# A change to a kernel

A Trainium2 kernel in raw Bass. Each change is traced through the code before it is run; then its result is given, and at the end why.

## The inputs

From the reference program:

~~~python
D_MODEL = 1024
BATCH = 1
SEQ = 128
DEPTH = 1
DEC_BATCH = 1
DEC_SEQ = 512
PAST_LEN = 128
GRID_W = 64
CONV_W = 512
CONV_K = 3
RET_HEADS = 4
RET_DK = 128
RET_DV = 128
RET_W = RET_HEADS * RET_DV
MIX_W = CONV_W + RET_W
IN_COLS = 3 * CONV_W + 2 * RET_HEADS * RET_DK + 2 * RET_W
CHUNK = 128
N_GROUPS = 4
EXPERTS_PER_GROUP = 8
N_EXPERTS = N_GROUPS * EXPERTS_PER_GROUP
TOP_K_INNER = 2
D_EXPERT = 256
ROPE_BASE = 10000.0
EPS = 1e-6
kernel_name = "hybrid_conv_retention_hmoe_diffusion_step"
_drawn_inputs = setup_inputs
def setup_inputs(seed: int = 0) -> dict:
    key = jax.random.key(seed)
    ks = jax.random.split(key, 24)
    f32 = jnp.float32
    nrm = lambda k, shape, s: jax.random.normal(k, shape, f32) * s
    base_decay = jnp.linspace(math.log(1.0 / 32.0), math.log(1.0 / 512.0), RET_HEADS, dtype=f32)
    st_shape = (DEC_BATCH, DEPTH, RET_HEADS, RET_DK, RET_DV)
    return {
        "x_prompt": nrm(ks[0], (BATCH, SEQ, D_MODEL), 1.0),
        "x_sample": nrm(ks[1], (DEC_BATCH, DEC_SEQ, D_MODEL), 1.0),
        "state_ret_fwd": nrm(ks[2], st_shape, 0.5),
        "state_ret_bwd": nrm(ks[3], st_shape, 0.5),
        "c": nrm(ks[4], (DEC_BATCH, D_MODEL), 1.0),
        "c_ctx": nrm(ks[5], (D_MODEL,), 1.0),
        "norm_mix_g": 1.0 + nrm(ks[6], (DEPTH, D_MODEL), 0.02),
        "norm_ffn_g": 1.0 + nrm(ks[7], (DEPTH, D_MODEL), 0.02),
        "w_ada": nrm(ks[8], (DEPTH, D_MODEL, 6 * D_MODEL), 0.5 * D_MODEL ** -0.5),
        "b_ada": nrm(ks[9], (DEPTH, 6 * D_MODEL), 0.02),
        "w_in": nrm(ks[10], (DEPTH, D_MODEL, IN_COLS), D_MODEL ** -0.5),
        "conv_w": nrm(ks[11], (DEPTH, CONV_K, CONV_W), CONV_K ** -0.5),
        "ret_decay_fwd": base_decay[None, :] + nrm(ks[12], (DEPTH, RET_HEADS), 0.01),
        "ret_decay_bwd": base_decay[None, :] + nrm(ks[13], (DEPTH, RET_HEADS), 0.01),
        "w_out": nrm(ks[14], (DEPTH, MIX_W, D_MODEL), MIX_W ** -0.5),
        "w_router_group": nrm(ks[15], (DEPTH, D_MODEL, N_GROUPS), D_MODEL ** -0.5),
        "b_router_group": nrm(ks[16], (DEPTH, N_GROUPS), 0.01),
        "w_router_expert": nrm(ks[17], (DEPTH, D_MODEL, N_EXPERTS), D_MODEL ** -0.5),
        "b_router_expert": nrm(ks[18], (DEPTH, N_EXPERTS), 0.01),
        "w_gate_e": nrm(ks[19], (DEPTH, N_EXPERTS, D_MODEL, D_EXPERT), D_MODEL ** -0.5),
        "w_up_e": nrm(ks[20], (DEPTH, N_EXPERTS, D_MODEL, D_EXPERT), D_MODEL ** -0.5),
        "w_down_e": nrm(ks[21], (DEPTH, N_EXPERTS, D_EXPERT, D_MODEL), D_EXPERT ** -0.5),
        "final_norm_g": 1.0 + nrm(ks[22], (D_MODEL,), 0.02),
    }
def setup_inputs(seed=0):
    import zlib
    import numpy as np
    out = dict(_drawn_inputs(seed))
    spreads = {}
    factors = {'state_ret_fwd': 3.157,
     'state_ret_bwd': 3.066,
     'norm_ffn_g': 4.75,
     'b_router_group': 8.0,
     'b_router_expert': 8.0,
     'final_norm_g': 2.825}
    for name, (base, spread) in spreads.items():
        noise = np.random.default_rng([zlib.crc32(name.encode()), seed]).standard_normal(out[name].shape)
        drawn = base * np.exp(spread * noise) if base else spread * noise
        out[name] = __import__('jax').numpy.asarray(drawn.astype(out[name].dtype))
    for name, factor in factors.items():
        out[name] = (out[name] * factor).astype(out[name].dtype)
    return out
~~~

## The kernel

This version passes the check below. Parts that the changes do not touch are left out, as marked.

~~~python
from contextlib import ExitStack
import numpy as np
import concourse.bass as bass
from concourse import mybir
P = 128
D = 1024
KT = D // P
NT = 5
TOK = NT * P
LAT = TOK - P
GRID_W = 64
CB = 4
# ... lines 13 to 16 left out
EXPERTS = 32
# ... lines 18 to 20 left out
BLK = 64
OVB = 22
MAX_SPLIT = TOK // BLK - 1
PAIRS = EXPERTS // 2
EPS = 1e-6
RING = 4
NSLOT = 5
SLOT = KT * 2 * DE + 2 * D
ADA_FIRST = 4
ADA_ALL = 12
N_IN = 7
IN_ORDER = (1, 2, 0, 3, 4, 5, 6)
FIRST_EXPERT_ITEM = ADA_ALL + N_IN + 2
ADA_ORDER = (0, 2, 1, 3)
X_PARTS = (slice(0, 1), slice(1, 3), slice(3, 5))
MOD_TURNS = ((4, 5), (6,), (7,), (8,), (9,))
LATE_MODS = (10, 11)
FAR = 65536
QUARTER = SL // 4
PIECE = KT * QUARTER
PIECES = 4 * N_IN
CONV_PIECES = 12
UNITS = 6
HALF_K = KT // 2
HALF_TOK = TOK // 2
SLOTS = (3, None, 1, 2) + (0, 1, 2, 0, 1, 2, 0) + (1, 2, 0, 3, 1, 2, 0, 3) + (1, 2)
E_SLOTS = (1, 2, 0, 4, 3)
CHOICE = (640, 1280)
RANK = 256
BEFORE = 1920
BOTH = 1440
RANKED = 808
F32 = mybir.dt.float32
F32R = mybir.dt.float32r
I32 = mybir.dt.int32
ALU = mybir.AluOpType
ACT = mybir.ActivationFunctionType
X = mybir.AxisListType.X
CONSTS = {}
def const_table():
    i = np.arange(P, dtype=np.float64)
    parts = {}
    parts["ident"] = np.eye(P)
    parts["before"] = (i[:, None] < i[None, :]) * 1.0
    parts["ones"] = np.ones((P, 1))
    parts["sel_pair"] = np.stack([i % 32 == 0, i % 32 == 1], 1) * 1.0
    bias = np.zeros((P, ADA_ALL, 32))
    for s in range(ADA_ALL):
        bias[s, s, 0:2] = 1.0
    parts["sel_bias"] = bias.reshape(P, -1)
    parts["k_pos"] = np.stack([P - 1 - i, i], 1)
    bc = lambda row: np.repeat(np.asarray(row, np.float64).reshape(1, -1), P, 0)
    parts["desc_group"] = bc(GROUPS - np.arange(GROUPS))
    parts["desc_inner"] = bc(PER_GROUP - np.arange(PER_GROUP))
# ... lines 75 to 81 stand in the diff
    early["fwd_gap"] = np.maximum(i[None, :] - i[:, None], 0)
    early["bwd_gap"] = np.maximum(i[:, None] - i[None, :], 0)
    early["fwd_on"] = (i[None, :] >= i[:, None]) * 1.0
    early["bwd_on"] = (i[:, None] >= i[None, :]) * 1.0
    early["q_pos_f"] = bc(i + 1)
    early["q_pos_b"] = bc(P - i)
    pos = np.arange(LAT)
    pairs = DH // 4
    freqs = (10000.0 ** (-(np.arange(pairs, dtype=np.float32) * 2.0 / (DH // 2)))).astype(np.float32)
    ang = np.concatenate([(pos // GRID_W).astype(np.float32)[:, None] * freqs,
                          (pos % GRID_W).astype(np.float32)[:, None] * freqs], -1)
    cos, sin = np.cos(ang.astype(np.float64)), np.sin(ang.astype(np.float64))
    c2 = np.repeat(cos, 2, 1)
    s2 = np.stack([-sin, sin], -1).reshape(LAT, DH)
    chunked = lambda a: a.reshape(LAT // P, P, DH).transpose(1, 0, 2).reshape(P, -1)
    rope = np.concatenate([chunked(c2), chunked(s2)], 1)
    at = 0
    for name, a in parts.items():
        CONSTS[name] = (at, at + a.shape[1])
        at += a.shape[1]
    at = 0
    for name, a in early.items():
        CONSTS[name] = (at, at + a.shape[1])
        at += a.shape[1]
    pack = lambda d: np.ascontiguousarray(np.concatenate(list(d.values()), 1).astype(np.float32))
    return pack(parts), pack(early), np.ascontiguousarray(rope.astype(np.float32))
def layer(nc, a, y_prompt, y_sample, new_f, new_b):
    kept_w = a["c_kept"].shape[1]
    early_w = a["c_early"].shape[1]
    xn2_rows = nc.dram_tensor("expert_in_rows", (TOK, D), F32, kind="Internal").ap()
    mod_rows = nc.dram_tensor("mod_rows", (4, 2, D), F32, kind="Internal").ap()
    half_rows = nc.dram_tensor("expert_out_rows", (2 * 2 * TOK, SL), F32, kind="Internal").ap()
    y_rows = half_rows.rearrange("(r h) n -> r (h n)", h=2)
    with ExitStack() as ctx:
        def sb(name, shape, dt=F32):
            return ctx.enter_context(nc.sbuf_tensor(name, shape, dt))
        def sem(name):
            return ctx.enter_context(nc.semaphore(name))
        bank = [ctx.enter_context(nc.psum_tensor(f"bank{b}", [P, SL], F32)) for b in range(8)]
        def offset_of(words):
            return nc.sbuf_base - 4 * words
        def over_it(name, words, offset):
            return nc.alloc_sbuf_tensor_at(name, [P, words], F32R, offset=offset)
        ring = sb("ring", [P, RING, SLOT])
        slot3 = offset_of(SLOT)
        w_hi = [over_it(f"w_hi{b}", PIECE, slot3 + 8 * PIECE * b) for b in range(2)]
        w_lo = [over_it(f"w_lo{b}", PIECE, slot3 + 8 * PIECE * b + 4 * PIECE) for b in range(2)]
        x = sb("x", [P, NT, D])
        xn_lo = over_it("xn_lo", KT * TOK, offset_of(NT * D))[:, :].rearrange("p (k t) -> p k t", k=KT)
        kept = sb("kept", [P, kept_w])
        cs = sb("cs", [P, KT, 32])
# ... lines 133 to 144 left out
        tail = [ring[:, s, KT * SL:SLOT] for s in range(RING)]
# ... lines 146 to 199 left out
        def hit(t, j):
            n = 2 * t + j
            return modsum[:, BLK * n:BLK * n + BLK] if n < 8 else b_ada_all[:, BLK * (n - 8):BLK * (n - 8) + BLK]
# ... lines 203 to 205 left out
        hit_ov = arena_b[:, 3328:3328 + 2 * NT * BLK].rearrange("p (n s) -> p n s", n=2 * NT)
        tagged_ov = arena_b[:, 3328 + 2 * NT * BLK:3328 + 2 * NT * (BLK + OVB)].rearrange("p (n b) -> p n b", n=2 * NT)
# ... lines 208 to 229 left out
        ring_in = [sem(f"ring_in{s}") for s in range(NSLOT)]
        down_in = [sem(f"down_in{s}") for s in range(NSLOT)]
# ... lines 232 to 237 left out
        mod_mm, mod_ev, modrow_mm, modcol_mm, modrow_ev, mod_out = (sem(n) for n in (
            "mod_mm", "mod_ev", "modrow_mm", "modcol_mm", "modrow_ev", "mod_out0"))
# ... lines 240 to 258 left out
        wout_mm, x1_ready = sem("wout_mm"), sem("x1_ready")
        ssq2_done, ms2_done, root2_done, xn2_ready, xn2T_mm, xn2T_ev, rt_mm, lg_ready = (sem(n) for n in (
            "ssq2_done", "ms2_done", "root2_done", "xn2_ready", "xn2T_mm", "xn2T_ev", "rt_mm", "lg_ready"))
        exp_in, exp_out, chosen, rank_mm, placed, routed, xs_out = (sem(n) for n in (
            "exp_in", "exp_out", "chosen", "rank_mm", "placed", "routed", "xs_out"))
# ... lines 264 to 266 left out
        xe_in = [sem("xe_in0"), sem("xe_in1")]
        xe_mm, xe_ready, gu_mm, silu_done, hid_done, ht_mm, ht_ready, down_mm, y_ev = (sem(n) for n in (
            "xe_mm", "xe_ready", "gu_mm", "silu_done", "hid_done", "ht_mm", "ht_ready", "down_mm", "y_ev"))
# ... lines 270 to 276 left out
        step = sem("dve_step")
# ... lines 278 to 282 left out
        assert len(items) == FIRST_EXPERT_ITEM
# ... lines 284 to 298 left out
        early_uses = [SLOTS.count(s) for s in range(NSLOT)]
        e_slot = E_SLOTS
# ... lines 301 to 311 left out
        def used_up(eng, piece):
            if piece < CONV_PIECES:
                eng.wait_ge(proj_mm, piece + 1)
            elif piece % 4 == 3:
# ... lines 316 to 325 left out
        def expert_slot(s):
            return ring[:, s, :] if s < RING else arena_ab[:, 0:SLOT]
# ... lines 328 to 333 left out
        def released(eng, slot, item):
            before = [n for n in range(item) if SLOTS[n] == slot]
            if not before:
                return
            kind, s = items[before[-1]]
            if slot == 3 and len(before) == 1:
                eng.wait_ge(proj_mm, proj_groups(N_IN))
            elif kind == "ada":
                eng.wait_ge(mod_mm, s + 1)
            elif kind == "in":
                eng.wait_ge(w_lo_ready, 4 * (s + 1) + 3)
            else:
                eng.wait_ge(wout_mm, 2 * NT - 1 + s)
        block = ctx.enter_context(nc.Block())
        @block.sync
        def _(sp):
            sp.dma_start(cvec[:, 0, :], a["c_ctx"].rearrange("(p k) -> p k", k=KT)).then_inc(c_in, 16)
            sp.dma_start(cvec[:, 1, :], a["c"][0].rearrange("(p k) -> p k", k=KT)).then_inc(c_in, 16)
            sp.dma_start(x[:, 0, :], a["x_prompt"][0]).then_inc(x_in[0], 16)
            sp.dma_start(kept[:, :], a["c_kept"]).then_inc(kept_in, 16)
            latent = a["x_sample"][0].rearrange("(t p) n -> p t n", p=P)
            sp.dma_start(x[:, 1:3, :], latent[:, 0:2, :]).then_inc(x_in[1], 16)
            sp.dma_start(x[:, 3:5, :], latent[:, 2:4, :]).then_inc(x_in[2], 16)
            sp.dma_start(b_ada, a["b_ada"].rearrange("a (s n) -> (a s) n", n=SL)).then_inc(b_ada_in, 16)
            def gate_up_weights(s, gate_src, up_src):
                sp.dma_start(w_gate(s), gate_src).then_inc(ring_in[s], 16)
                sp.dma_start(w_up(s), up_src).then_inc(ring_in[s], 16)
            def down_weights(s, down_src):
                sp.dma_start(w_down(s), down_src).then_inc(down_in[s], 16)
            for n in (0, 1, ADA_FIRST, 2, 3):
                if n == ADA_FIRST:
                    lo = SL * IN_ORDER[0]
                    sp.dma_start(wide(n)[:, 0:HALF_K, :], win_v[:, 0:HALF_K, lo:lo + SL]).then_inc(first_in, 16)
                else:
                    lo = SL * ADA_ORDER[n]
                    sp.dma_start(wide(n), ada_v[:, :, lo:lo + SL]).then_inc(ada_second_in if n == 1 else ring_in[slot_of(n)], 16)
            lo = SL * IN_ORDER[0]
            sp.dma_start(wide(ADA_FIRST)[:, HALF_K:KT, :], win_v[:, HALF_K:KT, lo:lo + SL]).then_inc(ring_in[slot_of(ADA_FIRST)], 16)
            sp.dma_start(early, a["c_early"]).then_inc(decay_in, 16)
            for n, (kind, s) in enumerate(items):
                if n <= ADA_FIRST:
                    continue
                released(sp, slot_of(n), n)
                if kind == "ada":
                    src = ada_v[:, :, SL * s:SL * s + SL]
                elif kind == "in":
                    src = win_v[:, :, SL * IN_ORDER[s]:SL * IN_ORDER[s] + SL]
                else:
                    src = wout_v[:, :, SL * s:SL * s + SL]
                sp.dma_start(wide(n), src).then_inc(ring_in[slot_of(n)], 16)
            sp.wait_ge(new_out, 32)
            for c in range(3):
                sp.wait_ge(mod_out[c], 16)
                sp.wait_ge(rows_in[c], 32 if c == 3 else 16)
# ... lines 388 to 409 stand in the diff
                with sp.Fori(0, count) as m:
                    for j in range(2):
                        sp.wait_ge(down_mm, m * 2 + (EXPERTS - 1 + j))
                        who = sp.value_load(ov_tab[0:1, bass.ds(m * 2 + j, 1)], min_val=0, max_val=EXPERTS - 1)
                        ex = bass.ds(who, 1)
                        gate_up_weights(e_slot[j], gv[ex].rearrange("e p k n -> (e p) k n"),
                                        uv[ex].rearrange("e p k n -> (e p) k n"))
                        down_weights(e_slot[j], dv[ex].rearrange("e p h n -> (e p) h n"))
            sp.wait_ge(y_out[0], count * 16 + 8 * EXPERTS)
            sp.wait_ge(y_out[1], count * 16 + 8 * EXPERTS)
            sp.sem_inc(y_all, 1)
            for t in range(NT):
                for j in range(2):
                    sp.dma_start(got[:, t, j, :], y_rows[j * TOK + P * t:j * TOK + P * t + P, :]).then_inc(got_in[t], 16)
            for t in range(NT):
                sp.wait_ge(out_ready, t + 1)
                dst = y_prompt[0] if t == 0 else y_sample[0, P * (t - 1):P * t, :]
                sp.dma_start(dst, outb[:, t % 2, :]).then_inc(stored[t % 2], 16)
            sp.wait_ge(stored[0], 16 * 3)
            sp.wait_ge(stored[1], 16 * 2)
        @block.gpsimd
        def _(pool):
            pool.dma_start(mix_cols[:, :], a["mix_cols"]).then_inc(g_mix_in, 16)
            for h in range(UNITS):
                pool.wait_ge(w_hi_ready, h + 1)
                pool.tensor_tensor(unit_part(w_lo, h), unit_source(h), unit_part(w_hi, h), ALU.subtract).then_inc(w_lo_ready, 1)
            for p_ in range(PIECES):
                if p_ >= 3:
                    pool.wait_ge(w_hi_ready, p_ + 4)
                    w = wide(ADA_FIRST + p_ // 4)
                    pool.tensor_tensor(as_piece(w_lo[p_ % 2], p_), piece_of(w, p_), as_piece(w_hi[p_ % 2], p_),
                                       ALU.subtract).then_inc(w_lo_ready, 1)
                if p_ == 4:
                    pool.dma_start(tail[1][:, 0:1024], a["c_rope"]).then_inc(small_in, 16)
                    for tap in range(3):
                        pool.dma_start(conv_w[:, tap, :], a["conv_w"][0, tap].rearrange("(m p) -> p m", p=P),
                                       allow_slow_non_contiguous=True).then_inc(small_in, 16)
                if p_ == 5:
                    pool.dma_start(w_router[:, :, 0:GROUPS],
                                   a["w_router_group"][0].rearrange("(p k) n -> p k n", k=KT)).then_inc(small_in, 16)
                    pool.dma_start(w_router[:, :, GROUPS:],
                                   a["w_router_expert"][0].rearrange("(p k) n -> p k n", k=KT)).then_inc(small_in, 16)
                    pool.dma_start(b_router[:, 0:GROUPS], a["b_router_group"].partition_broadcast(P)).then_inc(small_in, 16)
                    pool.dma_start(b_router[:, GROUPS:], a["b_router_expert"].partition_broadcast(P)).then_inc(small_in, 16)
                if p_ == 6:
                    pool.dma_start(sbk[:, 3, :].rearrange("p (h n) -> p h n", h=HEADS),
                                   a["state_ret_bwd"][0, 0].rearrange("h d e -> d h e")).then_inc(state_in, 16)
                    pool.dma_start(sfw.rearrange("p (h n) -> p h n", h=HEADS),
                                   a["state_ret_fwd"][0, 0].rearrange("h d e -> d h e")).then_inc(state_in, 16)
            pool.wait_ge(st_ready, 5)
# ... lines 460 to 465 left out
            def rows_back(c):
                if c == 3:
                    for half in range(2):
                        pool.dma_start(second_gate[BLK * half:BLK * half + BLK, :, :],
                                       mod_rows[c][:, SL * half:SL * half + SL].partition_broadcast(BLK)).then_inc(rows_in[c], 16)
# ... lines 471 to 484 left out
            for t in range(NT):
                pool.wait_ge(xn2_ready, t + 1)
                pool.dma_start(xn2_rows[P * t:P * t + P, :], xn2[t]).then_inc(xs_out, 16)
            def gather_rows(p_, column):
                pool.indirect_dma_start(xe[:, p_, :], None, xn2_rows, bass.IndirectOffsetOnAxis(ap=column, axis=0),
                                        bounds_check=TOK - 1, oob_is_err=False).then_inc(xe_in[p_], 16)
            pool.wait_ge(xs_out, 16 * NT)
# ... lines 492 to 494 left out
            def result_rows_out(n, p_, column):
                pool.wait_ge(y_ev, n + 1)
                pool.indirect_dma_start(half_rows, bass.IndirectOffsetOnAxis(ap=column, axis=0), ysb[:, p_, :], None,
# ... lines 498 to 524 left out
        def _(act):
# ... lines 526 to 577 left out
            def projected(n):
# ... lines 579 to 585 left out
                elif s == 1:
                    ins = act.activation(kk[:, t, :], src, ACT.Copy, scale=float(DH) ** -0.5)
                elif s == 2:
# ... lines 589 to 592 left out
            for p_ in range(PIECES):
# ... lines 594 to 599 left out
                elif p_ >= 3 and p_ + 2 < PIECES:
# ... lines 601 to 638 left out
            def mod_sum(s):
                n = s - ADA_FIRST
                act.wait_ge(mod_mm, s + 1)
                if n >= 1:
                    act.wait_ge(modrow_mm, n)
# ... lines 644 to 647 left out
            def late_mod_row(n):
                act.wait_ge(modrow_mm, LATE_MODS[n] - ADA_FIRST + 1)
                act.activation(late_row[96:98, n, :], bank[3][96:98, :], ACT.Copy).then_inc(modrow_ev, 1)
            def mod_row(s):
                n = s - ADA_FIRST
                c = n // 2
                act.wait_ge(modrow_mm, n + 1)
# ... lines 655 to 673 left out
            for t in range(NT):
                act.wait_ge(x1_ready, 2 * t + 2)
# ... lines 676 to 684 left out
                for half in range(2):
                    act.wait_ge(xn2T_mm, 2 * t + half + 1)
# ... lines 687 to 693 left out
            def silu(n, p_):
                act.wait_ge(gu_mm, n + 1)
                act.activation(sgate[BLK:2 * BLK, p_, :], bank[2 + p_][0:BLK, 0:DE], ACT.Silu).then_inc(silu_done, 1)
            def hidden_evacuate(n, p_):
                act.wait_ge(ht_mm, n + 1)
                act.activation(hidT[:, p_, :, :], bank[4 + p_][:, 0:2 * BLK].rearrange("p (c s) -> p c s", c=2),
# ... lines 700 to 726 left out
        def _(pe):
# ... lines 728 to 867 left out
            def mod_row(s):
# ... lines 869 to 872 left out
                pe.matmul(bank[7][32 * c:32 * c + 2, :], k("sel_pair"), modsum[:, :], start=True, stop=True).then_inc(modrow_mm, 1)
# ... lines 874 to 908 left out
            def project(t, half):
# ... lines 910 to 912 left out
                if n >= 4:
                    pe.wait_ge(x1_ready, n - 3)
# ... lines 915 to 918 left out
                last.then_inc(wout_mm, 1)
            def router_T(t):
                pe.wait_ge(xn2_ready, t + 1)
                for kt in range(KT):
# ... lines 923 to 925 left out
                    if kt % 4 == 3:
                        last.then_inc(xn2T_mm, 1)
            def router(t):
                pe.wait_ge(xn2T_ev, 2 * t + 2)
                if t >= 1:
                    pe.wait_ge(lg_ready, t)
                for kt in range(KT):
                    last = pe.matmul(bank[6][:, 0:GROUPS + EXPERTS], xn2T[:, t % 2, kt, :], w_router[:, kt, :],
                                     start=(kt == 0), stop=(kt == KT - 1))
                last.then_inc(rt_mm, 1)
            def ranks(t):
                pe.wait_ge(chosen, t + 1)
                if t >= 1:
                    pe.wait_ge(placed, t)
                both = rt[:, BOTH + EXPERTS * (t % 2):BOTH + EXPERTS * (t % 2) + EXPERTS]
                pe.matmul(bank[7][:, 0:32], k("before"), both, start=True, stop=True)
                pe.matmul(bank[7][:, 32:64], k("ones").broadcast_to([P, P]), both, start=True, stop=True).then_inc(rank_mm, 1)
            def slots(t):
                pe.wait_ge(placed, t + 1)
                cols = slice(64 + PAIRS * t, 64 + PAIRS * t + PAIRS)
                for j in range(2):
                    mine = tagged(t, j).rearrange("p (e two) -> p two e", two=2)
                    for half in range(2):
                        last = pe.matmul(bank[7][BLK * half:BLK * half + BLK, cols], hit(t, j), mine[:, half, :],
                                         start=(j == 0), stop=(j == 1))
                last.then_inc(slot_mm, 1)
            pe.wait_ge(small_in, 16 * 8)
            for t in range(NT):
                project(t, 0)
                if t >= 1:
                    router_T(t - 1)
                if t == NT - 1:
                    router(t - 1)
                project(t, 1)
                if 1 <= t < NT - 1:
                    router(t - 1)
                if t >= 3:
                    slots(t - 3)
                if t >= 2:
                    ranks(t - 2)
            def late_mod(n):
                s = LATE_MODS[n]
                if n == 0:
                    pe.wait_ge(x1_ready, 2 * (NT - 1))
                    pe.wait_ge(b_late_in, 16)
                pe.wait_ge(mod_ev, s)
                landed(pe, N_IN + s)
                w = wide(N_IN + s)
                pe.matmul(bank[2][0:32, :], k("sel_bias")[0:2, 32 * n:32 * n + 32], b_late, start=True, stop=False)
                for kt in range(KT):
                    j = kt % 4
                    last = pe.matmul(bank[2][32 * j:32 * j + 32, :], cs[:, kt, :], w[:, kt, :],
                                     start=(0 < kt < 4), stop=(kt >= 4))
                last.then_inc(mod_mm, 1)
            def late_mod_row(n):
                s = LATE_MODS[n]
                pe.wait_ge(mod_ev, s + 1)
                pe.wait_ge(modrow_ev, s - ADA_FIRST)
                pe.matmul(bank[3][96:98, :], k("sel_pair"), late_sum[n], start=True, stop=True).then_inc(modrow_mm, 1)
            late_mod(0)
# ... lines 986 to 995 stand in the diff
            def out_table():
                pe.wait_ge(tags_ready, 1)
                for t in range(NT):
                    cols = slice(2 * EXPERTS * min(t, 1), 2 * EXPERTS * min(t, 1) + 2 * EXPERTS)
                    for j in range(2):
                        for half in range(2):
# ... lines 1002 to 1008 stand in the diff
                    if kt % 4 == 3:
                        last.then_inc(xe_mm, 1)
            def gate_up(s, p_, pair, hid_before=None):
                for kt in range(KT):
                    lhs = xeT[:, pair, kt, BLK * p_:BLK * p_ + BLK]
                    pe.matmul(bank[2 + p_][0:BLK, 0:DE], lhs, w_gate(s)[:, kt, :], start=(kt == 0), stop=(kt == KT - 1))
                    if hid_before is not None and kt == KT - 1:
                        pe.wait_ge(hid_done, hid_before)
                    last = pe.matmul(bank[2 + p_][BLK:2 * BLK, 0:DE], lhs, w_up(s)[:, kt, :],
                                     start=(kt == 0), stop=(kt == KT - 1))
                last.then_inc(gu_mm, 1)
            def hidden_T(p_):
                for c in range(2):
                    last = pe.transpose(bank[4 + p_][:, BLK * c:BLK * c + BLK], hid[0:BLK, p_, P * c:P * c + P],
                                        ident[0:BLK, 0:BLK])
                last.then_inc(ht_mm, 1)
            def down(s, p_, hid_next=None):
                for c in range(2):
                    for half in range(2):
                        if hid_next is not None and c == 1 and half == 1:
                            pe.wait_ge(hid_done, hid_next)
                        last = pe.matmul(bank[6 + p_][BLK * half:BLK * half + BLK, :], hidT[:, p_, c, :],
                                         w_down(s)[:, c, SL * half:SL * half + SL], start=(c == 0), stop=(c == 1))
                last.then_inc(down_mm, 1)
            pe.wait_ge(xe_in[0], 16)
            rows_T(0, range(KT))
            def finish(n):
                pe.wait_ge(ht_ready, n + 1)
                if n == 0:
                    pe.wait_ge(row_out_ready, 1)
                if n >= 2:
                    pe.wait_ge(y_ev, n - 1)
                s = e_slot[n % NSLOT]
                pe.wait_ge(down_in[s], 16 * (n // NSLOT + 1))
                down(s, n % 2)
            for n in range(EXPERTS):
                s, p_, pair = e_slot[n % NSLOT], n % 2, (n // 2) % 2
                pe.wait_ge(ring_in[s], 16 * early_uses[s] + 32 * (n // NSLOT + 1))
                pe.wait_ge(xe_ready, 2 * (n // 2) + 2)
# ... lines 1048 to 1053 stand in the diff
                if n // 2 + 1 < PAIRS:
                    pe.wait_ge(xe_in[1 - pair], 16 * ((n // 2 + 1) // 2 + 1))
                    rows_T(1 - pair, range(4 * p_, 4 * p_ + 4))
                if n >= 1:
                    finish(n - 1)
            pe.wait_ge(hid_done, EXPERTS)
            hidden_T((EXPERTS - 1) % 2)
            finish(EXPERTS - 1)
            pe.wait_ge(routed, 1)
            count = pe.value_load(ov_tab[0:1, OVB:OVB + 1], min_val=0, max_val=OVB // 2 - 1)
            with pe.If(count > 0):
                pe.wait_ge(ht_ready, EXPERTS)
                pe.wait_ge(ov_tags_ready, 1)
                for n in range(2 * NT):
                    lo = 64 * (1 + min(n // 2, 1))
                    for half in range(2):
                        pe.matmul(bank[5][BLK * half:BLK * half + BLK, lo:lo + 2 * OVB], hit_ov[:, n, :], tag_ov[:, n, :],
                                  start=(n in (0, 2)), stop=(n in (1, 2 * NT - 1)))
                for n in range(2 * NT):
                    mine = tagged_ov[:, n, :].rearrange("p (m two) -> p two m", two=2)
                    for half in range(2):
                        last = pe.matmul(bank[4][BLK * half:BLK * half + BLK, 0:OVB // 2], hit_ov[:, n, :], mine[:, half, :],
                                         start=(n == 0), stop=(n == 2 * NT - 1))
                last.then_inc(ov_slot_mm, 1)
                pe.wait_ge(idx_ov_ready, 1)
                with pe.Fori(0, count) as m:
                    pe.wait_ge(xe_in[0], m * 16 + 16 * (PAIRS // 2 + 1))
                    rows_T(0, range(KT))
                    pe.wait_ge(xe_ready, m * 2 + (2 * PAIRS + 2))
                    for j in range(2):
                        s = e_slot[j]
                        pe.wait_ge(ring_in[s], m * 32 + (16 * early_uses[s] + 32 * (EXPERTS // NSLOT + 2)))
                        pe.wait_ge(down_in[s], m * 16 + 16 * (EXPERTS // NSLOT + 2))
                        gate_up(s, j, 0, None if j == 0 else m * 2 + (EXPERTS + 1))
                    for j in range(2):
                        hidden_T(j)
                        pe.wait_ge(ht_ready, m * 2 + (EXPERTS + 1 + j))
                        pe.wait_ge(y_ev, m * 2 + (EXPERTS - 1 + j))
                        down(e_slot[j], j, m * 2 + (EXPERTS + 2) if j == 0 else None)
        @block.vector
        def _(dve):
            steps = [0]
            def then(ins):
                steps[0] += 1
                ins.then_inc(step, 1)
                dve.wait_ge(step, steps[0])
            def tt(out, in0, in1, op):
                return dve.tensor_tensor(out, in0, in1, op)
            dve.memset(cs[:, :, :], 0.0).then_inc(cs_zero, 1)
            dve.wait_ge(kept_in, 16)
            for n, tiles in enumerate(X_PARTS):
# ... lines 1105 to 1272 left out
            def residual(t, half):
                n = 2 * t + half
                cols = slice(SL * half, SL * half + SL)
                dve.wait_ge(wout_mm, n + 1)
                if n:
                    dve.wait_ge(x1_ready, n)
                then(tt(part, bank[n % 4][:, :], rows[0][:, min(t, 1), cols], ALU.mult))
                tt(x[:, t, cols], x[:, t, cols], part, ALU.add).then_inc(x1_ready, 1)
            def second_norm(t):
                dve.wait_ge(x1_ready, 2 * t + 2)
# ... lines 1283 to 1330 left out
            def place(t):
# ... lines 1332 to 1334 left out
                for j in range(2):
                    then(tt(spread.rearrange("p g j -> p (g j)"), choice(j, t), rank(t), ALU.mult))
                    then(dve.tensor_reduce(ranked(t, j), spread.rearrange("p g j -> p (g j)"), X, ALU.add))
                    dve.tensor_scalar(hit(t, j), k("slot_index"), ranked(t, j), None, ALU.is_equal)
# ... lines 1339 to 1374 left out
            def hidden(p_):
                tt(hid[0:BLK, p_, :].rearrange("p (c q) -> p q c", c=2),
                   sgate[BLK:2 * BLK, p_, :].rearrange("p (q c) -> p q c", c=2),
                   bank[2 + p_][BLK:2 * BLK, 0:DE].rearrange("p (q c) -> p q c", c=2), ALU.mult).then_inc(hid_done, 1)
# ... lines 1379 to 1401 left out
            def overflow_slots():
                mine, past, place_in, block_no = rt[:, RANKED:RANKED + 2 * NT], per(1100), per(1110), per(1120)
                grid = rt[:, 1130:1130 + 2 * NT * MAX_SPLIT].rearrange("p (n m) -> p n m", m=MAX_SPLIT)
                dve.wait_ge(xs_out, 16 * NT)
                then(tt(grid, over(mine, MAX_SPLIT), row_over(k("splits"), 2 * NT), ALU.is_ge))
                then(dve.tensor_reduce(past, grid, X, ALU.add))
                then(dve.scalar_tensor_tensor(out=place_in, in0=past, scalar=float(-BLK), in1=mine, op0=ALU.mult, op1=ALU.add))
# ... lines 1409 to 1411 left out
                then(tt(hit_ov, row_over(k("slot_index"), 2 * NT), over(place_in, BLK), ALU.is_equal))
# ... lines 1413 to 1415 left out
            w_sel = rt[:, 10:20].rearrange("p (t j) -> p t j", j=2)
            def weights():
                dve.wait_ge(exp_out, 1)
                gsum, e21, w = rt[:, 0:5], rt[:, 65:70], rt[:, 5:10]
                then(dve.tensor_reduce(gsum, rt[:, 40:60].rearrange("p (t g) -> p t g", t=NT), X, ALU.add))
                then(dve.scalar_tensor_tensor(out=w, in0=e21, scalar=1.0, in1=gsum, op0=ALU.add, op1=ALU.mult))
                then(dve.reciprocal(w, w))
                dve.tensor_copy(w_sel[:, :, 0], w)
                then(tt(w_sel[:, :, 1], w, e21, ALU.mult))
            def out_tags():
                mine = b_ada_all[:, 128:128 + 2 * NT * EXPERTS].rearrange("p (t j n) -> p t j n", t=NT, j=2)
                choices = [te(flat2(CHOICE[j])) for j in range(2)]
                dve.tensor_copy(tag_out[:, :, 0, 0:EXPERTS], mine[:, :, 0, :])
                dve.scalar_tensor_tensor(out=tag_out[:, :, 1, 0:EXPERTS], in0=choices[1], scalar=float(TOK), in1=mine[:, :, 1, :],
                                         op0=ALU.mult, op1=ALU.add)
                for j in range(2):
                    last = tt(tag_out[:, :, j, EXPERTS:2 * EXPERTS], choices[j], over(w_sel[:, :, j], EXPERTS), ALU.mult)
                last.then_inc(tags_ready, 1)
            def out_rows():
                dve.wait_ge(table_mm, 1)
                dest, none = rt[:, 240:240 + EXPERTS], rt[:, 420:420 + EXPERTS]
                e_ = EXPERTS
                dve.tensor_copy(g_ctx, bank[6][:, e_:2 * e_])
                dve.tensor_copy(g_lat, bank[6][:, 3 * e_:4 * e_])
                then(dve.tensor_copy(dest, bank[6][:, 0:e_]))
                then(tt(dest, dest, bank[6][:, 2 * e_:3 * e_], ALU.add))
                then(dve.tensor_scalar(none, dest, 0.0, float(FAR), ALU.is_equal, ALU.mult))
                then(dve.tensor_scalar(dest, dest, 2.0, k("row_half"), ALU.mult, ALU.add))
                tt(row_out[:, :], dest, none, ALU.add).then_inc(row_out_ready, 1)
                dve.wait_ge(row_out_ready, 1)
            def gate_rows(p_, lat, ctx_):
                then(dve.tensor_scalar(gate_row[:, p_, :], second_gate[:, 1, :], lat, None, ALU.mult))
                then(dve.scalar_tensor_tensor(out=gate_row[:, p_, :], in0=second_gate[:, 0, :], scalar=ctx_, in1=gate_row[:, p_, :],
                                              op0=ALU.mult, op1=ALU.add))
            def results(n, p_):
                dve.wait_ge(down_mm, n + 1)
                if n >= 2:
                    dve.wait_ge(y_out[p_], 16 * (n // 2))
                tt(ysb[:, p_, :], bank[6 + p_][:, :], gate_row[:, p_, :], ALU.mult).then_inc(y_ev, 1)
            def block_table():
                tab = rt[:, 2464:2465 + OVB]
                own = rt[:, 500:500 + OVB * EXPERTS].rearrange("p (b e) -> p b e", b=OVB)
                then(tt(own, row_over(ends, OVB), over(k("ov_index"), EXPERTS), ALU.is_le))
                then(dve.tensor_reduce(tab[:, 0:OVB], own, X, ALU.add))
                then(dve.tensor_scalar(tab[:, 0:OVB], tab[:, 0:OVB], float(EXPERTS - 1), None, ALU.min))
                pair_on = rt[:, 2490:2490 + OVB // 2]
                then(tt(pair_on, k("ov_index").rearrange("p (m two) -> p m two", two=2)[:, :, 0],
                        ends[:, EXPERTS - 1:EXPERTS].broadcast_to([P, OVB // 2]), ALU.is_lt))
                then(dve.tensor_reduce(tab[:, OVB:OVB + 1], pair_on, X, ALU.add))
                dve.tensor_copy(ov_tab[:, :], tab).then_inc(routed, 1)
# ... lines 1466 to 1472 stand in the diff
                rows_evacuate(0, half)
            for n in range(EXPERTS):
                dve.wait_ge(silu_done, n + 1)
                hidden(n % 2)
                if n // 2 + 1 < PAIRS:
# ... lines 1478 to 1483 stand in the diff
                gate_rows(n % 2, g_lat[:, n:n + 1], g_ctx[:, n:n + 1])
                if n == 0:
                    overflow_counts()
                elif n == 2:
                    overflow_slots()
                elif n == 4:
                    block_table()
            results(EXPERTS - 1, (EXPERTS - 1) % 2)
            count = dve.value_load(ov_tab[0:1, OVB:OVB + 1], min_val=0, max_val=OVB // 2 - 1)
            with dve.If(count > 0):
                def ov(ins, n):
                    ins.then_inc(ov_step, 1)
                    dve.wait_ge(ov_step, n)
                second = tagged_ov.rearrange("p (t j) b -> p t j b", j=2)[:, :, 1, :]
                on = tag_ov[:, :, OVB:2 * OVB]
                ov(dve.tensor_scalar(on, tagged_ov, 0.0, None, ALU.is_gt), 1)
                dve.tensor_copy(tag_ov[:, :, 0:OVB], tagged_ov)
                ov(dve.tensor_copy(rt[:, 240:250], rt[:, 10:20]), 2)
                ov(dve.scalar_tensor_tensor(out=tag_ov.rearrange("p (t j) b -> p t j b", j=2)[:, :, 1, 0:OVB],
                                            in0=on.rearrange("p (t j) b -> p t j b", j=2)[:, :, 1, :], scalar=float(TOK), in1=second,
                                            op0=ALU.mult, op1=ALU.add), 3)
                tt(on, on, over(rt[:, 240:250], OVB), ALU.mult).then_inc(ov_tags_ready, 1)
                dve.wait_ge(ov_slot_mm, 1)
                token, none = rt[:, 300:300 + OVB // 2], rt[:, 320:320 + OVB // 2]
                ov(dve.tensor_copy(token, bank[4][:, 0:OVB // 2]), 4)
                ov(dve.tensor_scalar(none, token, 0.0, float(FAR), ALU.is_equal, ALU.mult), 5)
                dve.scalar_tensor_tensor(out=idx_ov[:, :], in0=token, scalar=-1.0, in1=none, op0=ALU.add,
                                         op1=ALU.add).then_inc(idx_ov_ready, 1)
                dest, empty = rt[:, 340:340 + OVB], rt[:, 370:370 + OVB]
                dve.tensor_copy(g_ctx_ov, bank[5][:, 64 + OVB:64 + 2 * OVB])
                dve.tensor_copy(g_lat_ov, bank[5][:, 128 + OVB:128 + 2 * OVB])
                ov(dve.tensor_copy(dest, bank[5][:, 64:64 + OVB]), 6)
                ov(tt(dest, dest, bank[5][:, 128:128 + OVB], ALU.add), 7)
                ov(dve.tensor_scalar(empty, dest, 0.0, float(FAR), ALU.is_equal, ALU.mult), 8)
                ov(dve.tensor_scalar(dest, dest, 2.0, k("row_half"), ALU.mult, ALU.add), 9)
                tt(row_out_ov[:, :], dest, empty, ALU.add).then_inc(ov_rows_ready, 1)
                dve.wait_ge(ov_rows_ready, 1)
                for m in range(OVB // 2 - 1):
                    with dve.If(count > m):
                        for half in range(2):
                            dve.wait_ge(xe_mm, 2 * m + (2 * PAIRS + 1 + half))
                            rows_evacuate(0, half)
                        for j in range(2):
                            dve.wait_ge(silu_done, m * 2 + (EXPERTS + 1 + j))
                            hidden(j)
                        for j in range(2):
                            n = EXPERTS + 2 * m + j
                            ov(dve.tensor_scalar(gate_row[:, j, :], second_gate[:, 1, :], g_lat_ov[:, 2 * m + j:2 * m + j + 1], None,
                                                 ALU.mult), 10 + 4 * m + 2 * j)
                            ov(dve.scalar_tensor_tensor(out=gate_row[:, j, :], in0=second_gate[:, 0, :],
# ... lines 1534 to 1565 left out
def kernel(**inputs):
# ... lines 1567 to 1569 left out
    arrays = {f"in_{n}": np.ascontiguousarray(inputs[n]) for n in _INS}
    arrays["in_final_norm_g"] = arrays["in_final_norm_g"].reshape(1, D)
    columns = [inputs["norm_mix_g"].reshape(D), inputs["b_ada"].reshape(6, D)[0], inputs["b_ada"].reshape(6, D)[1]]
    arrays["in_mix_cols"] = np.ascontiguousarray(np.concatenate([np.asarray(c).reshape(KT, P).T for c in columns], 1))
# ... lines 1574 to 1577 left out
    outs = [nc.dram_tensor(f"out_{i}", s, mybir.dt.from_np(np.dtype(d)), kind="ExternalOutput").ap()
# ... lines 1579 to 1582 left out
~~~

## The check

Each version is built for the chip and then run in the instruction-level simulator with its race detector on. The run must end, and the outputs must be finite and agree with the reference within bounds. A version can fail by a data race, a semaphore race, a deadlock, NaN or inf, wrong values, a read of memory that it has not written, or a refusal by the build. The simulator fills memory that was never written with NaN and refuses most reads of bytes that still belong to an earlier tile.

## Change 1, to the kernel above

~~~diff
--- before.py
+++ after.py
@@ -75,7 +75,8 @@
     parts["splits"] = bc(BLK * (1 + np.arange(MAX_SPLIT)))
     parts["block_row"] = bc(BLK * np.arange(EXPERTS))
     parts["ov_index"] = bc(np.arange(OVB))
-    parts["slot_index"] = bc(np.arange(BLK))
+    line, column = (np.arange(BLK) & 3) + 4 * (np.arange(BLK) >> 5), (np.arange(BLK) >> 2) & 7
+    parts["slot_index"] = bc(8 * line + np.where(line % 2, 7 - column, column))
     parts["row_half"] = ((i >= BLK) - 2.0)[:, None]
     parts["token_tag"] = np.arange(NT)[None, :] * P + i[:, None] + 1
     early = {}
@@ -388,22 +389,35 @@
             gv = a["w_gate_e"][0].rearrange("e (p k) n -> e p k n", k=KT)
             uv = a["w_up_e"][0].rearrange("e (p k) n -> e p k n", k=KT)
             dv = a["w_down_e"][0].rearrange("e (p h) n -> e p h n", h=2)
-            for n in range(EXPERTS):
-                if n < NSLOT and e_slot[n] < RING:
-                    released(sp, e_slot[n], FIRST_EXPERT_ITEM)
-                    if e_slot[n] in (0, 3):
-                        sp.wait_ge(modrow_mm, 7 if e_slot[n] == 0 else 8)
-                elif n < NSLOT:
-                    sp.wait_ge(xs_out, 16 * NT)
-                    sp.wait_ge(xn2T_mm, 2 * NT)
-                    sp.wait_ge(x1_ready, 2 * NT)
-                    sp.wait_ge(wout_mm, 2 * NT)
-                else:
-                    sp.wait_ge(gu_mm, n - NSLOT + 1)
+            def gate_up_of(n):
                 gate_up_weights(e_slot[n % NSLOT], gv[n], uv[n])
-                if n >= NSLOT:
-                    sp.wait_ge(down_mm, n - NSLOT + 1)
+            def down_of(n):
                 down_weights(e_slot[n % NSLOT], dv[n])
+            for n in range(2):
+                released(sp, e_slot[n], FIRST_EXPERT_ITEM)
+                gate_up_of(n)
+                down_of(n)
+            released(sp, e_slot[2], FIRST_EXPERT_ITEM)
+            gate_up_of(2)
+            sp.wait_ge(xs_out, 16 * NT)
+            sp.wait_ge(xn2T_mm, 2 * NT)
+            sp.wait_ge(x1_ready, 2 * NT)
+            sp.wait_ge(wout_mm, 2 * NT)
+            gate_up_of(3)
+            down_of(3)
+            sp.wait_ge(modrow_mm, 7)
+            down_of(2)
+            released(sp, e_slot[4], FIRST_EXPERT_ITEM)
+            sp.wait_ge(modrow_mm, 8)
+            sp.wait_ge(xe_in[0], 16)
+            sp.wait_ge(xe_in[1], 16)
+            gate_up_of(4)
+            down_of(4)
+            for n in range(NSLOT, EXPERTS):
+                sp.wait_ge(gu_mm, n - NSLOT + 1)
+                gate_up_of(n)
+                sp.wait_ge(down_mm, n - NSLOT + 1)
+                down_of(n)
             sp.wait_ge(routed, 1)
             count = sp.value_load(ov_tab[0:1, OVB:OVB + 1], min_val=0, max_val=OVB // 2 - 1)
             with sp.If(count > 0):
@@ -986,10 +1000,10 @@
             router_T(NT - 1)
             slots(NT - 3)
             ranks(NT - 2)
+            router(NT - 1)
+            slots(NT - 2)
             late_mod_row(0)
-            router(NT - 1)
             late_mod(1)
-            slots(NT - 2)
             ranks(NT - 1)
             slots(NT - 1)
             late_mod_row(1)
@@ -1002,7 +1016,6 @@
                             last = pe.matmul(bank[6][BLK * half:BLK * half + BLK, cols], hit(t, j), tag_out[:, t, j, :],
                                              start=(t < 2 and j == 0), stop=(t in (0, NT - 1) and j == 1))
                 last.then_inc(table_mm, 1)
-            out_table()
             def rows_T(p_, tiles):
                 for kt in tiles:
                     last = pe.transpose(bank[kt // 4][:, P * (kt % 4):P * (kt % 4) + P], xe[:, p_, P * kt:P * kt + P], ident)
@@ -1048,6 +1061,8 @@
                 if n >= 2:
                     pe.wait_ge(hid_done, n - 1)
                 gate_up(s, p_, pair)
+                if n == 0:
+                    out_table()
                 if n >= 1:
                     pe.wait_ge(hid_done, n)
                     hidden_T(1 - p_)
@@ -1466,7 +1481,6 @@
             row_table()
             weights()
             out_tags()
-            out_rows()
             dve.wait_ge(mod_out[3], 16)
             for half in range(2):
                 dve.wait_ge(xe_mm, half + 1)
@@ -1478,6 +1492,7 @@
                     dve.wait_ge(xe_mm, n + 3)
                     rows_evacuate((n // 2 + 1) % 2, n % 2)
                 if n == 0:
+                    out_rows()
                     dve.wait_ge(rows_in[3], 32)
                 if n >= 1:
                     results(n - 1, (n - 1) % 2)
~~~

### Trace

1. The diff, hunk by hunk.
 - `slot_index` constant: same width of 64, new values.
 - Sync engine: first-round weight loads for experts 0 to 4 (slots 1, 2, 0, 4, 3) are unrolled. Expert 3 moves ahead of `modrow_mm` 7, expert 2's down load moves behind it, and expert 4 gains waits on `xe_in`.
 - Tensor engine: `router(NT-1)` (bank 6) and `slots(NT-2)` (bank 7) move ahead of `late_mod_row(0)` (bank 3) and `late_mod(1)` (bank 2).
 - Tensor engine: `out_table()` (bank 6, `table_mm`) moves from before `rows_T` to after expert 0's `gate_up`.
 - Vector engine: `out_rows()` moves from before the first `rows_evacuate` into n == 0.

2. `slot_index`. For i = 0..3, line is 0..3 and column is 0, giving 0, 15, 16, 31. For i = 4 it is line 0, column 1, value 1. For i = 32 it is line 4, value 32. For i = 63 it is line 7, column 7, reversed to 0, value 56. (i & 3, i >> 5) covers 8 lines and (i >> 2) & 7 covers 8 columns; reversing odd lines keeps the map one to one on 0..63. Does a permuted slot break a later row? `hit(t, j)` compares this row with the rank, and the same `hit` is the stationary operand of both `slots` (which token to fetch) and `out_table` (destination row and weight). Partition p therefore fetches and returns the same token. `hit_ov` does the same with `place_in` in 0..63. Empty slots still read zero and become `FAR`. The values agree.

3. Sync engine, experts 0 and 1: `released` for slots 1 and 2 resolves to the output weights, items 19 and 20, so `wout_mm` 9 and 10, as before.

4. Expert 2, slot 0. The last item in slot 0 is 17, ada s = 10, so the wait is `mod_mm` 11, reached by `late_mod(0)`, the last reader of `wide(17)`. SLOT = 8·512 + 2048 = 6144 words. `wide` spans 8·512 = 4096 words, and `tail` begins at KT·SL = 4096, which leaves 2048 words for down. Is anything under gate and up still live until `modrow_mm` 7? The old wait of 7 covered both loads; the new one covers only `down_of(2)`. `late_mod_row(0)` reads `late_sum[0]`, whose address is left out. The kept wait before the down load fits a buffer in `tail[0]`; the printed lines show no other object under slot 0's first 4096 words.

5. Expert 3, slot 4 = `arena_ab[:, 0:SLOT]`. The four waits on `xs_out`, `xn2T_mm`, `x1_ready` and `wout_mm` remain. What goes is the earlier `modrow_mm` 7. That implied, through tensor order, `slots(2)`, `ranks(3)` and `mod_ev` 11. `xn2T_mm` 10 still implies everything up to `router_T(4)`, including `router(3)`, since matmuls complete in program order. `slots(2)` reads `hit` in `modsum` or `b_ada_all`, and `ranks` reads `rt`. The arena's layout and `tagged` are left out, so an overlap cannot be shown. `router(4)` and `late_mod(1)` were never covered by 7, so their operands gain no exposure.

6. Expert 4, slot 3: `mod_mm` 12 by `released`, `modrow_mm` 8, then `xe_in` 16 on both. Can these hang? The gather into `xe[:, 1]` is needed by the tensor engine at n = 0, before expert 1, so it cannot hang on expert 4's weights. Experts 0 to 3 are already issued. The later gather into the same `xe` half must follow the transposes of the first, which wait for 16, so 16 means the first gather landed; later increments only raise it. Per-slot order on `ring_in` and `down_in` is unchanged: expert 5 follows in slot 1 after `gu_mm` 1 and `down_mm` 1. The last trip, n = 31, waits 27 as before.

7. Tensor reorder. New order: `router_T(4)`, `slots(2)`, `ranks(3)`, `router(4)`, `slots(3)`, `late_mod_row(0)`, `late_mod(1)`, `ranks(4)`, `slots(4)`, `late_mod_row(1)`. `router(4)` waits `xn2T_ev` 10 and `lg_ready` 4. `xn2T_ev` comes from evacuations of `router_T(4)`, already issued. A hang would need the scalar engine to wait on `modrow_mm` 7 before that evacuation; its interleaving is left out, and the printed t loop holds the evacuation itself. `slots(3)` waits `placed` 4, which needs `rank_mm` 4 from `ranks(3)`, also issued. If the vector engine does tile 4's logits before `place(3)`, `router(4)` now stands ahead too, so both orders run.

8. Bank 7. The Trainium skill's PSUM page makes any two engines in one bank and quadrant at one time a collision, whatever the columns. `slots(3)` waits `placed` 4, so `place(3)` has finished reading the ranks. `ranks(4)` follows with `placed` 4, and `slots(4)` waits `placed` 5. Each slot group opens with start at j = 0 and closes at j = 1 with no foreign matmul between, so no partial sum loses its written bits. `late_mod_row(0)` still waits `mod_ev` 11 and `modrow_ev` 6; `late_mod(1)` still waits `mod_ev` 11, so bank 2 is free.

9. `out_table` later. `gate_up(0)` uses bank 2, last held by `late_mod(1)` and drained before `late_mod_row(1)` through `mod_ev` 12. `rows_T(0)` uses banks 0 and 1, whose residual reads end by `x1_ready` 10. `out_table` waits `tags_ready`, which `out_tags` raises before the vector engine enters the rows. Bank 6 then holds the table until `out_rows` has read it; `finish(0)`, the first `down` into bank 6, waits `row_out_ready` 1.

10. Is there a cycle at n = 0? Tensor: `gate_up(0)`, `out_table`, then `rows_T(1, 0..3)` for `xe_mm` 3. Vector: `silu_done` 1, `hidden(0)`, `xe_mm` 3, then `out_rows` on `table_mm` 1. All are produced in that order. At n = 1 the tensor engine passes `hid_done` 1, `hidden_T(0)` and `rows_T` (`xe_mm` 4), then `finish(0)` on `row_out_ready`, raised at n = 0. The vector's `results(0)` waits `down_mm` 1 afterwards. No cycle.

11. Does `out_table` now read bytes overwritten meanwhile? Between `out_tags` and `table_mm` the new writers are `rows_evacuate` (`xeT`), `silu` (`sgate`) and `hidden` (`hid`). `hit` lies in `modsum` and `b_ada_all`, which none of them names. `tag_out`'s address is left out. `overflow_counts` runs after `out_rows`, and `hit_ov` is written only at n = 2.

12. `g_lat`, `g_ctx` and `row_out` are first read after `out_rows`: `gate_rows(0)` follows it on the vector engine, and the scatter waits `y_ev` 1. The `then` counter increases in emission order, so moving the call keeps it consistent.

13. Weighing. No printed line shows a fault. The riskiest new accesses are gate and up of expert 2 before `modrow_mm` 7, closed for the wide weights by `mod_mm` 11, and `out_table` after `rows_evacuate`, closed on bank 6 by `row_out_ready`. Aliases in omitted declarations remain the doubt; a data race there would be the likeliest failure. The forecast is a pass.

Verdict before the run: it passes the check (chance of passing: 74 in 100).

### Result

The version passed the check. It also gave the right result on a Trainium2 chip.

## Why change 1 passed

A near version failed with a data race:

~~~text
PsumBankConflict: PSUM bank conflict (core 0): DVE READ(bank7) and the earlier PE WRITE(bank7) both use PSUM bank 7, partitions 0-31, and nothing orders them: the earlier instruction is PE instruction #1572 and engine DVE is only synchronized with PE instructions through #1569.
Prior Instruction I-3203 :  PE Matmult out=[dt.float32@bank7_set+112:[[512, 64], [1, 16]]] in=[dt.float32@b_ada_rows_set+352:[[512, 128], [2, 16]], dt.float32@modsum_set+448:[[512, 128], [1, 64]]] start_tensor_calc=False stop_tensor_calc=True tile_size=(128, 64) tile_position=(0, 0) 
[cut]
~~~

From that version to this one:

~~~diff
--- before.py
+++ after.py
@@ -1002,8 +1002,8 @@
             ranks(NT - 2)
             router(NT - 1)
+            slots(NT - 2)
             late_mod_row(0)
             late_mod(1)
             ranks(NT - 1)
-            slots(NT - 2)
             slots(NT - 1)
             late_mod_row(1)
~~~

The easiest break was bank 7, shared by ranks and slot tables. `ranks(t)` raises `rank_mm`, after which `place(t)` may read its ranks, and any tensor write to bank 7 emitted later but before a wait for `placed` t + 1 is unordered with that read. Here `slots(NT - 2)` stands before `ranks(NT - 1)`. Matmuls complete in program order, as the Trainium skill's TensorE page says, so `rank_mm` 5 also covers `slots(3)`. The next bank 7 writer, `slots(4)`, has `pe.wait_ge(placed, t + 1)`, that is 5.

The near version put `slots(NT - 2)` after `ranks(NT - 1)`. Its own wait, `placed` 4, covers only `place(3)`; `place(4)` may already be reading. The message fits: offset 112 = 64 + 16·3 and `modsum` offset 448 = 64·7, so the write is the j = 1 matmul of `slots(3)`. #1572 is likely third of four after the last `ranks(4)` matmul, #1569, the point to which the vector engine was synchronized. The message does not name the read; it is likely `place(4)`'s.

The deciding rule, bank and quadrant rather than columns, comes from the message and the Trainium skill's PSUM page. The kernel before the change also had `slots(NT - 2)` ahead of `ranks(NT - 1)`, which protected it.

The trace in hindsight. The forecast was right. Step 8 decided it: it named the bank rule and the order `slots(3)`, `ranks(4)`, `slots(4)` with `placed` 4, 4 and 5. It closed the read by `place(3)` but did not spell out that `place(4)`'s read is ordered after `slots(3)` through `rank_mm` 5, and step 13 named other accesses as the riskiest. Two steps are loose. Step 10 says that the vector engine's waits are produced in the order it lists, but the tensor engine raises `table_mm` 1 before `xe_mm` 3, which is harmless. Step 11's list of new writers is short: `gate_up(0)` now raises `gu_mm` 1 ahead of `out_table`, so the load `gate_up_of(5)` into slot 1 may also run beside `out_table`. Steps 4, 5, 7 and 11 rested on left-out lines: the address of `late_sum`, the arena's layout, the scalar engine's interleaving and the address of `tag_out`. The pass settles for the checker that none of these gave a fault here; the chip run gave the right result.

To carry over. When tensor-engine blocks that share a PSUM bank are reordered, check for each write after a block that releases a reader whether its own wait covers that reader's latest turn, even when the columns are disjoint.
